# A change to a kernel

A Trainium2 kernel in Tile. Each change is traced through the code before it is run; then its result is given, and at the end why.

## The inputs

From the reference program:

~~~python
D_MODEL = 1024
BATCH = 1
SEQ = 256
DEPTH = 2
D_CONV = D_MODEL // 2
D_POOL = D_MODEL // 2
CONV_K = 31
POOL_WINDOWS = (2, 4, 8, 16)
N_POOL_GROUPS = len(POOL_WINDOWS)
POOL_GROUP = D_POOL // N_POOL_GROUPS
POOL_OUT_GROUP = D_MODEL // N_POOL_GROUPS
N_BRANCHES = 2
D_IN = 2 * D_CONV + D_POOL + N_BRANCHES * D_MODEL
N_EXPERT_GROUPS = 4
EXPERTS_PER_GROUP = 8
N_EXPERTS = N_EXPERT_GROUPS * EXPERTS_PER_GROUP
TOP_K = 2
D_EXPERT = D_MODEL // 4
N_MOD = 6
EPS = 1e-6
kernel_name = "hybrid_conformer_pool_hmoe_adaln"
_drawn_inputs = setup_inputs
def setup_inputs(seed: int = 0) -> dict:
    key = jax.random.key(seed)
    ks = jax.random.split(key, 24)
    f32 = jnp.float32
    nrm = lambda k, shape, scale: (jax.random.normal(k, shape, f32) * scale)
    return {
        "x": nrm(ks[0], (BATCH, SEQ, D_MODEL), 1.0),
        "c": nrm(ks[1], (BATCH, D_MODEL), 1.0),
        "mixer_norm_g": 1.0 + nrm(ks[2], (DEPTH, D_MODEL), 0.05),
        "w_ada": nrm(ks[3], (DEPTH, D_MODEL, N_MOD * D_MODEL), 0.5 * D_MODEL ** -0.5),
        "b_ada": nrm(ks[4], (DEPTH, N_MOD * D_MODEL), 0.02),
        "w_in": nrm(ks[5], (DEPTH, D_MODEL, D_IN), D_MODEL ** -0.5),
        "conv_w": nrm(ks[6], (DEPTH, CONV_K, D_CONV), CONV_K ** -0.5),
        "conv_b": nrm(ks[7], (DEPTH, D_CONV), 0.02),
        "conv_ln_g": 1.0 + nrm(ks[8], (DEPTH, D_CONV), 0.05),
        "conv_ln_b": nrm(ks[9], (DEPTH, D_CONV), 0.02),
        "w_conv_out": nrm(ks[10], (DEPTH, D_CONV, D_MODEL), D_CONV ** -0.5),
        "b_conv_out": nrm(ks[11], (DEPTH, D_MODEL), 0.02),
        "pool_w": nrm(ks[12], (DEPTH, N_POOL_GROUPS, POOL_GROUP, POOL_OUT_GROUP), POOL_GROUP ** -0.5),
        "pool_scale": 1.0 + nrm(ks[13], (DEPTH, D_MODEL), 0.1),
        "w_out": nrm(ks[14], (DEPTH, D_MODEL, D_MODEL), D_MODEL ** -0.5),
        "ffn_norm_g": 1.0 + nrm(ks[15], (DEPTH, D_MODEL), 0.05),
        "w_router_group": nrm(ks[16], (DEPTH, D_MODEL, N_EXPERT_GROUPS), D_MODEL ** -0.5),
        "b_router_group": nrm(ks[17], (DEPTH, N_EXPERT_GROUPS), 0.01),
        "w_router_expert": nrm(ks[18], (DEPTH, D_MODEL, N_EXPERTS), D_MODEL ** -0.5),
        "b_router_expert": nrm(ks[19], (DEPTH, N_EXPERTS), 0.01),
        "w_expert_gate": nrm(ks[20], (DEPTH, N_EXPERTS, D_MODEL, D_EXPERT), D_MODEL ** -0.5),
        "w_expert_up": nrm(ks[21], (DEPTH, N_EXPERTS, D_MODEL, D_EXPERT), D_MODEL ** -0.5),
        "w_expert_down": nrm(ks[22], (DEPTH, N_EXPERTS, D_EXPERT, D_MODEL), D_EXPERT ** -0.5),
        "final_norm_g": 1.0 + nrm(ks[23], (D_MODEL,), 0.05),
    }
def setup_inputs(seed=0):
    import zlib
    import numpy as np
    out = dict(_drawn_inputs(seed))
    spreads = {}
    factors = {'mixer_norm_g': 2.668,
     'conv_b': 5.169,
     'conv_ln_g': 3.905,
     'conv_ln_b': 7.336,
     'b_conv_out': 6.111,
     'b_router_group': 25.222,
     'b_router_expert': 19.291}
    for name, (base, spread) in spreads.items():
        noise = np.random.default_rng([zlib.crc32(name.encode()), seed]).standard_normal(out[name].shape)
        drawn = base * np.exp(spread * noise) if base else spread * noise
        out[name] = __import__('jax').numpy.asarray(drawn.astype(out[name].dtype))
    for name, factor in factors.items():
        out[name] = (out[name] * factor).astype(out[name].dtype)
    return out
~~~

## The kernel

This version passes the check below. Parts that the changes do not touch are left out, as marked.

~~~python
from contextlib import ExitStack
import concourse.bass as bass
import concourse.tile as tile
from concourse import mybir
from concourse._compat import with_exitstack
F32 = mybir.dt.float32
F32R = mybir.dt.float32r
BF = mybir.dt.bfloat16
I32 = mybir.dt.int32
U32 = mybir.dt.uint32
AF = mybir.ActivationFunctionType
OP = mybir.AluOpType
AX = mybir.AxisListType
E = mybir.EngineType
PSUM = bass.MemoryType.PSUM
P = 128
D = 1024
KC = D // P
SEQ = 256
TT = SEQ // P
DEPTH = 2
DCONV = 512
CONV_K = 31
WINDOWS = (2, 4, 8, 16)
NG = 4
EPG = 8
NE = NG * EPG
DE = 256
EPS = 1e-6
CAP = 64
SPC = 256
NCHUNK = NE * CAP // SPC
RING = 13
NSLOT = RING + 2
RC = 8 + NE
BIG = 3.0e38
TAPS1, TAPS2 = 7, 6
ON_DVE = {0, 2, 4, 6, 8, 30, 32, 34, 36, 38}
@with_exitstack
def trunk(ctx, tc, x, c, mixer_norm_g, w_ada, b_ada, w_in, conv_w, conv_b, conv_ln_g, conv_ln_b,
          w_conv_out, b_conv_out, pool_w, pool_scale, w_out, ffn_norm_g,
          w_router_group, b_router_group, w_router_expert, b_router_expert,
          w_expert_gate, w_expert_up, w_expert_down, final_norm_g, out):
    nc = tc.nc
    cst = ctx.enter_context(tc.tile_pool(name="cst", bufs=1))
    ring = ctx.enter_context(tc.tile_pool(name="ring", bufs=RING))
    work = ctx.enter_context(tc.tile_pool(name="work", bufs=1))
    two = ctx.enter_context(tc.tile_pool(name="two", bufs=2))
    psA = ctx.enter_context(tc.tile_pool(name="psA", bufs=2, space=PSUM))
    psB = ctx.enter_context(tc.tile_pool(name="psB", bufs=2, space=PSUM))
    psT = ctx.enter_context(tc.tile_pool(name="psT", bufs=1, space=PSUM))
    psD = ctx.enter_context(tc.tile_pool(name="psD", bufs=3, space=PSUM))
    def pa(shape):
        return psA.tile(shape, F32, name="pa", tag="pa")
    def pb(shape):
        return psB.tile(shape, F32, name="pb", tag="pb")
    def pt(shape):
        return psT.tile(shape, F32, name="pt", tag="pt")
    def pd(shape):
        return psD.tile(shape, F32, name="pd", tag="pd")
    stream = []
    order = {}
    ordinal = []
    tiles = {}
    small = []
    extra = {}
    state = {"issued": 0, "done": -1, "mixers": -1}
    def plan(key, src, shape, slot=None):
        order[key] = len(stream)
        ordinal.append((ordinal[-1] if ordinal else 0) + (slot is None))
        stream.append((key, src, shape, slot))
    def trickle():
        if small:
            dst, src = small.pop(0)
            nc.sync.dma_start(out=dst, in_=src)
    def fits(i):
        key, _, _, slot = stream[i]
        if slot is None:
            return ordinal[i] - (ordinal[state["done"]] if state["done"] >= 0 else 0) <= RING
        return extra.get(slot, -1) <= state["done"] and state["mixers"] >= key[1]
    def issue():
        while state["issued"] < len(stream) and fits(state["issued"]):
            key, src, (a, b), slot = stream[state["issued"]]
            if slot is None:
                t = ring.tile([P, 2048], F32, name="wt", tag="wt")
            else:
                t = work.tile([P, 2048], F32, name="wx", tag=slot)
                extra[slot] = state["issued"]
            v = t[:, :a * b].rearrange("p (a b) -> p a b", b=b)
            nc.sync.dma_start(out=v, in_=src)
            tiles[key] = v
            state["issued"] += 1
            trickle()
    def need(*keys):
        return [tiles[k] for k in keys]
    def done(key):
        state["done"] = max(state["done"], order[key])
        issue()
    def plan_ada(l, m):
        v = w_ada[l].rearrange("(p k) n -> p k n", k=KC)
        for i in range(4):
            plan(("ada", l, m, i), v[:, 2 * i:2 * i + 2, m * D:(m + 1) * D], (2, D))
    def plan_in(l, g):
        v = w_in[l].rearrange("(p k) n -> p k n", k=KC)
        for i in range(2):
            if g < 2:
                c = g * 512 + i * 256
                yield ("in", l, g, i), v[:, :, c:c + 256], (KC, 256)
            else:
                yield ("in", l, g, i), v[:, 4 * i:4 * i + 4, g * 512:(g + 1) * 512], (4, 512)
    def plan_out(l):
        for nm, w, n in (("co", w_conv_out, 2), ("wo", w_out, 4)):
            v = w[l].rearrange("(j p) n -> p j n", p=P)
            for i in range(n):
                plan((nm, l, i), v[:, 2 * i:2 * i + 2, :], (2, D))
    def plan_pair(l, e):
        ents = []
        for nm, w in (("eg", w_expert_gate), ("eu", w_expert_up)):
            for j in range(2):
                ents.append(((nm, l, e + j), w[l, e + j].rearrange("(p k) h -> p k h", k=KC), (KC, DE)))
        for j in range(2):
            ents.append((("ed", l, e + j), w_expert_down[l, e + j].rearrange("(j p) n -> p j n", p=P), (2, D)))
        for i, (key, src, shape) in enumerate(ents):
            q = 3 * e + i
            slot = {RING: "X0", RING + 1: "wh"}.get(q % NSLOT) if q < 3 * NE - NSLOT else None
            plan(key, src, shape, slot)
    groups = [1, 0, 2, 5, 6, 3, 4]
    pre = {0: [(0, 0), (0, 1)], 1: []}
    fill = {0: {1: [(0, 2)]}, 1: {0: [(1, 2)]}}
    in_seq = {}
    late = {l: [(l, 3), (l, 4)] for l in range(DEPTH)}
    post = {0: [(0, 5), (1, 0), (1, 1)], 1: [(1, 5)]}
    for l in range(DEPTH):
        for a in pre[l]:
            plan_ada(*a)
        ents = [e for g in groups for e in plan_in(l, g)]
        ents[1], ents[2] = ents[2], ents[1]
        in_seq[l] = [e[0] for e in ents]
        for n, e in enumerate(ents):
            plan(*e)
            for a in fill[l].get(n, []):
                plan_ada(*a)
            if n == 12:
                plan(("pw", l), pool_w[l].rearrange("g c o -> c g o"), (4, 256))
        for a in late[l]:
            plan_ada(*a)
        plan_out(l)
        for a in post[l]:
            plan_ada(*a)
        for e in range(0, NE, 2):
            plan_pair(l, e)
    cT = cst.tile([P, KC], F32, name="cT")
    nc.scalar.dma_start(out=cT, in_=c[0].rearrange("(p k) -> p k", k=KC))
    xs = cst.tile([P, TT, D], F32, name="xs")
    for tt in range(TT):
        nc.scalar.dma_start(out=xs[:, tt, :], in_=x[0, tt * P:(tt + 1) * P, :])
    ident = cst.tile([P, P], F32, name="ident")
    ones = cst.tile([P, P], F32, name="ones")
    tri = cst.tile([P, P], BF, name="tri")
    onesb = cst.tile([P, P], BF, name="onesb")
    Q = cst.tile([P, 2, P], F32, name="Q")
    jmp = work.tile([P, P], I32, name="jmp", tag="xn")
    nc.gpsimd.iota(jmp, pattern=[[1, P]], base=0, channel_multiplier=-1)
    nc.vector.tensor_scalar(ident, jmp, 0.0, None, op0=OP.is_equal)
    nc.vector.tensor_scalar(tri, jmp, 0.0, None, op0=OP.is_gt)
    nc.vector.memset(ones, 1.0)
    nc.vector.memset(onesb, 1.0)
    nc.vector.memset(Q, 0.0)
    for j in range(4):
        nc.vector.memset(Q[32 * j:32 * j + 1, j // 2, :], 1.0)
    io32c = cst.tile([P, NE], F32, name="io32c")
    iog = cst.tile([P, NG, EPG], F32, name="iog")
    eb = cst.tile([P, NE], BF, name="eb")
    io32 = cst.tile([P, NE], F32, name="io32")
    io256 = cst.tile([P, SPC], F32, name="io256")
    ioch = cst.tile([P, NCHUNK], F32, name="ioch")
    for t, n, step in ((io32c, NE, CAP), (io32, NE, 1), (io256, SPC, 1), (ioch, NCHUNK, SPC)):
        nc.gpsimd.iota(t, pattern=[[step, n]], base=CAP if t is io32c else 0, channel_multiplier=0,
                       allow_small_or_imprecise_dtypes=True)
    nc.gpsimd.iota(iog, pattern=[[1, NG], [0, EPG]], base=0, channel_multiplier=0,
                   allow_small_or_imprecise_dtypes=True)
    nc.vector.tensor_scalar(eb, io32, float(CAP) / P, None, op0=OP.mult)
    mhalf = cst.tile([P, 2], F32, name="mhalf")
    nc.vector.memset(mhalf, -0.5)
    deps = cst.tile([P, 1], F32, name="deps")
    nc.vector.memset(deps, EPS)
    rc16 = cst.tile([P, 4, 16], F32, name="rc16")
    io16 = cst.tile([P, 16], F32, name="io16")
    nc.gpsimd.iota(io16, pattern=[[1, 16]], base=1, channel_multiplier=0,
                   allow_small_or_imprecise_dtypes=True)
    for gi, w in enumerate(WINDOWS):
        nc.vector.tensor_scalar(rc16[:, gi, :], io16, float(w), None, op0=OP.min)
    nc.vector.reciprocal(rc16, rc16)
    cact = cst.tile([P, KC], F32, name="cact")
    cb = cst.tile([P, KC, 32], F32, name="cb")
    nc.scalar.activation(cact, cT, AF.Silu)
    nc.vector.tensor_copy(cb, cact[:, :, None].to_broadcast([P, KC, 32]))
    L = [{} for _ in range(DEPTH)]
    def small_ada(l):
        s = L[l]
        s["bcol"] = cst.tile([P, 6, KC], F32, name=f"bcol{l}")
        small.append((s["bcol"], b_ada[l].rearrange("(m p k) -> p m k", p=P, k=KC)))
        for nm, v in (("mg", mixer_norm_g), ("fg", ffn_norm_g)):
            s[nm] = cst.tile([P, KC], F32, name=f"{nm}{l}")
            small.append((s[nm], v[l].rearrange("(p k) -> p k", k=KC)))
        for nm in ("A1", "B1", "A2", "B2"):
            s[nm] = cst.tile([P, KC], F32, name=f"{nm}{l}")
    def small_mix(l):
        s = L[l]
        rt = work.tile([P, 2 * P + D], F32, name="rows", tag="hT")
        rows = rt[:, :2 * P].rearrange("p (a c) -> p a c", c=P)
        nc.gpsimd.memset(rows, 0.0)
        s["brow"] = rt[:, 2 * P:]
        for z in (0, 64):
            small.append((s["brow"][z:z + 1, :], b_ada[l:l + 1, 2 * D:3 * D]))
        small.append((rows[:124, 0, :], conv_w[l].rearrange("k (j c) -> (k j) c", c=P)))
        o = 0
        for v in (conv_b, conv_ln_g, conv_ln_b, b_conv_out, pool_scale):
            n = v.shape[1] // P
            small.append((rows[o:o + n, 1, :], v[l].rearrange("(j c) -> j c", c=P)))
            o += n
        s["wr"] = wr = work.tile([P, KC, RC], F32, name="wr")
        nc.gpsimd.memset(wr, 0.0)
        small.append((wr[:, :, :NG], w_router_group[l].rearrange("(p k) g -> p k g", k=KC)))
        small.append((wr[:, :, EPG:], w_router_expert[l].rearrange("(p k) g -> p k g", k=KC)))
        s["br"] = work.tile([P, RC], F32, name="br")
        nc.gpsimd.memset(s["br"], -BIG)
        small.append((s["br"][:, :NG], b_router_group[l:l + 1, :].to_broadcast([P, NG])))
        small.append((s["br"][:, EPG:], b_router_expert[l:l + 1, :].to_broadcast([P, NE])))
        s["rows"] = rows
    def vec_cols(l):
        s = L[l]
        p = pt([P, 2, P])
        for i in range(2):
            nc.tensor.transpose(p[:, i, :], s["rows"][:, i, :], ident)
        col = work.tile([P, 152], F32, name="cols")
        nc.vector.tensor_copy(col[:, :124], p[:, 0, :124])
        nc.vector.tensor_copy(col[:, 124:], p[:, 1, :28])
        s["cw"] = col[:, :124].rearrange("p (k j) -> p k j", j=4)
        s["cb"], s["lg"], s["lb"] = (col[:, i:i + 4] for i in (124, 128, 132))
        s["bo"], s["ps"] = (col[:, i:i + 8] for i in (136, 144))
    def halves(v, h):
        return v.rearrange("p (m k) -> p m k", k=KC)[:, :, 4 * h:4 * h + 4]
    pending = []
    def flush(keep=None):
        held = []
        while pending:
            m, f = pending.pop(0)
            if m == keep:
                held.append((m, f))
            else:
                f()
        pending.extend(held)
    def ada(l, m):
        ada_mm(l, m)
        flush()
    def ada_mm(l, m):
        for _ in ada_gen(l, m):
            pass
    def ada_gen(l, m):
        s = L[l]
        row = m in (2, 5)
        ps = pd([P, 512])
        for i in range(4):
            w, = need(("ada", l, m, i))
            for a in range(2):
                for h in range(2):
                    j = 64 * h + 32 * a
                    nc.tensor.matmul(ps[j:j + 32, :], cb[:, 2 * i + a, :], halves(w[:, a, :], h),
                                     start=i == 0, stop=i == 3)
                    yield
            done(("ada", l, m, i))
        part = two.tile([P, 512], F32, name="part", bufs=3)
        nc.scalar.copy(part, ps)
        if row:
            pv = part.rearrange("p (m k) -> p m k", k=4)
            for h in range(2):
                r = slice(64 * h, 64 * h + 1)
                nc.gpsimd.tensor_tensor(pv[r], pv[r], halves(s["brow"][r], h), op=OP.add)
        def fin():
            if row:
                s["g1" if m == 2 else "g2"] = g = work.tile([P, D], F32, name="gb")
                for h in range(2):
                    p = pd([P, 512])
                    nc.tensor.matmul(p, Q[:, h, :], part, start=True, stop=True)
                    nc.scalar.copy(halves(g, h), p)
                return
            p = pt([P, 4, P])
            pk = part.rearrange("p (m k) -> p k m", k=4)
            for k in range(4):
                nc.tensor.transpose(p[:, k, :], pk[:, k, :], ident)
            nm = {0: "B1", 1: "A1", 3: "B2", 4: "A2"}[m]
            nc.vector.tensor_reduce(out=s[nm].rearrange("p (h k) -> p k h", h=2),
                                    in_=p[:, :, ::32].rearrange("p k (h a) -> p k h a", h=2), axis=AX.X, op=OP.add)
            nc.vector.tensor_tensor(s[nm], s[nm], s["bcol"][:, m, :], op=OP.add)
            if nm[0] == "A":
                nc.vector.scalar_tensor_tensor(s[nm], s[nm], 1.0, s["mg" if nm == "A1" else "fg"],
                                               op0=OP.add, op1=OP.mult)
        pending.append((m, fin))
    def square(tt, h, dst, ss):
        hs = slice(h * 512, (h + 1) * 512)
        nc.scalar.activation(dst[:, hs], xs[:, tt, hs], AF.Square, scale=float(D) ** -0.5, accum_out=ss[:, h:h + 1])
    def rms_scale(tt, dst, ss=None):
        if ss is None:
            ss = two.tile([P, 2], F32, name="ss")
            for h in range(2):
                square(tt, h, dst, ss)
        sm = two.tile([P, 1], F32, name="sm")
        nc.vector.scalar_tensor_tensor(sm, ss[:, 0:1], ss[:, 1:2], deps, op0=OP.add, op1=OP.add)
        rs = two.tile([P, 1], F32, name="rs", bufs=4)
        nc.gpsimd.tensor_tensor(rs, sm, mhalf[:, :1], op=OP.pow)
        return rs
    def rms(tt, dst):
        nc.vector.tensor_scalar(dst, xs[:, tt, :], rms_scale(tt, dst), None, op0=OP.mult)
    def transposes(tt, xn, hT, A, B):
        v = xn[:, tt, :].rearrange("p (m k) -> p k m", k=KC)
        for h in range(2):
            p = (pa if h == 0 else pb)([P, 4, P])
            for kk in range(4):
                nc.tensor.transpose(p[:, kk, :], v[:, 4 * h + kk, :], ident)
# ... lines 321 to 328 left out
    def mm3(o, ah, al, bh, bl, start, stop):
        nc.tensor.matmul(o, ah, bh, start=start, stop=False, skip_group_check=True)
        nc.tensor.matmul(o, ah, bl, start=False, stop=False, skip_group_check=True)
        nc.tensor.matmul(o, al, bh, start=False, stop=stop, skip_group_check=True)
    def mixer(l, mix):
        s = L[l]
        xn = work.tile([P, TT, D], F32, name="xn")
        hT = work.tile([P, 2, KC, SEQ], F32R, name="hhl", tag="big")
        for tt in range(TT):
            rms(tt, xn[:, tt, :])
        for h in range(2):
            ft = (mix, work)[h].tile([P, TT, 4, P], F32, name="hf", tag=("acc", "t1")[h])
            for tt in range(TT):
                v = xn[:, tt, :].rearrange("p (m k) -> p k m", k=KC)
                ts = slice(tt * P, (tt + 1) * P)
                p = (pa if h == 0 else pb)([P, 4, P])
                f = ft[:, tt]
                for kk in range(4):
# ... lines 347 to 353 left out
                        nc.vector.tensor_scalar(f[:, kk, :], p[:, kk, :], s["A1"][:, k:k + 1], s["B1"][:, k:k + 1],
                                                op0=OP.mult, op1=OP.add)
# ... lines 356 to 358 left out
        vpad = work.tile([P, 4, 30 + SEQ], F32, name="vpad")
        upad = work.tile([P, 4, 16 + SEQ], F32, name="upad", tag="gb")
        nc.gpsimd.memset(vpad[:, :, :30], 0.0)
        nc.gpsimd.memset(upad[:, :, :16], 0.0)
        sg = work.tile([P, 4, SEQ], F32, name="sg", tag="t1")
        acc = mix.tile([P, 4, SEQ], F32, name="acc")
        st = {}
        seq = in_seq[l] + [("co", l, i) for i in range(2)] + [("wo", l, i) for i in range(4)]
        bufs = [tuple(work.tile([P, 2, 1024], F32R, name=nm, tag=tag) for nm, tag in pair)
                for pair in ((("whi0", "xn"), ("wlo0", "wl0")), (("whi1", "wh"), ("wlo1", "wl1")))]
        sp = {}
        def do_split(n, hf):
            if n >= len(seq):
                return
            w = tiles[seq[n]]
            b = w.shape[2] // 2
            hi, lo = sp[n, hf] = [t[:, hf, :].rearrange("p (a b) -> p a b", b=b) for t in bufs[n % 2]]
            wv = w[:, :, hf * b:(hf + 1) * b]
            nc.scalar.copy(hi, wv)
            eng = nc.vector if 2 * n + hf in ON_DVE else nc.gpsimd
            eng.tensor_tensor(lo, wv, hi.bitcast(F32), op=OP.subtract)
            if hf:
                done(seq[n])
        def mms(n, hf):
            hi, lo = sp.pop((n, hf))
            if n < 4:
# ... lines 385 to 417 left out
        def conv(q):
            c = 0 if q < 4 else min(TAPS1 * (q - 4), 26) if q < 8 else 26 + TAPS2 * (q - 8)
            d = 0 if q < 4 else min(TAPS1 * (q - 3), 26) if q < 8 else 26 + TAPS2 * (q - 7)
            for t, j in taps[c:26 if q == 7 else d]:
                src = vpad[:, j, t:t + SEQ]
                w = s["cw"][:, t, j:j + 1]
                if t == 0:
                    nc.vector.tensor_scalar(acc[:, j, :], src, w, s["cb"][:, j:j + 1], op0=OP.mult, op1=OP.add)
                else:
                    nc.vector.scalar_tensor_tensor(acc[:, j, :], src, w, acc[:, j, :], op0=OP.mult, op1=OP.add)
        n16 = 16 + SEQ
        def pw_of(i):
            return st["pw"][:, 3:7] if i % 2 else st["pw"][:, 0:4]
        def pool_sum(i):
            if i == 0:
                st["pw"] = work.tile([P, 7, n16], F32, name="pw", tag="hT")
            prev = pw_of(i - 1) if i else upad
            d = 1 << i
            lo = (1, 3, 7, 16)[i]
            nc.gpsimd.tensor_tensor(pw_of(i)[:, i:, lo:], prev[:, i:, lo:], prev[:, i:, lo - d:n16 - d], op=OP.add)
        def pool_mean(i):
            if i == 0:
                st["pooled"] = work.tile([P, 4, SEQ], F32, name="pooled", tag="t1")
            cur = pw_of(i)
            nc.vector.scalar_tensor_tensor(st["pooled"][:, i, 16:], cur[:, i, 32:], 1.0 / WINDOWS[i], upad[:, i, 32:],
                                           op0=OP.mult, op1=OP.subtract)
            f = two.tile([P, 16], F32, name="f16")
            nc.vector.tensor_tensor(f, cur[:, i, 16:32], rc16[:, i, :], op=OP.mult)
            nc.vector.tensor_tensor(st["pooled"][:, i, :16], f, upad[:, i, 16:32], op=OP.subtract)
        def pool_out(m2):
            pw = tiles["pw", l]
            p = pd([P, 2, SEQ])
            for q in range(2):
                nc.tensor.matmul(p[:, q, :], pw[:, m2, q * P:(q + 1) * P], st["pooled"][:, m2, :],
                                 start=True, stop=True)
            for q in range(2):
                m = 2 * m2 + q
                nc.vector.scalar_tensor_tensor(st["mixed"][:, m, :], p[:, q, :], s["ps"][:, m:m + 1],
                                               st["mixed"][:, m, :], op0=OP.mult, op1=OP.mult)
        def ln_a():
            pm = pd([P, SEQ])
            for j in range(4):
                nc.tensor.matmul(pm, ones, acc[:, j, :], start=j == 0, stop=j == 3)
            nc.vector.scalar_tensor_tensor(acc, pm[:, None, :].to_broadcast([P, 4, SEQ]), -1.0 / DCONV, acc,
                                           op0=OP.mult, op1=OP.add)
            sq = work.tile([P, 4, SEQ], F32, name="sq", tag="vpad")
            nc.scalar.activation(sq, acc, AF.Square)
            st["sq"] = sq
        def ln_b():
            pv = pt([P, TT])
            for tt in range(TT):
                for j in range(4):
                    nc.tensor.matmul(pv[:, tt:tt + 1], st["sq"][:, j, tt * P:(tt + 1) * P], ones[:, :1],
                                     start=j == 0, stop=j == 3)
            ve = two.tile([P, TT], F32, name="ve")
            nc.vector.tensor_scalar(ve, pv, 1.0 / DCONV, EPS, op0=OP.mult, op1=OP.add)
            rs = two.tile([P, TT], F32, name="rs2")
            nc.gpsimd.tensor_tensor(rs, ve, mhalf, op=OP.pow)
            rb = work.tile([P, TT, P], F32, name="rb", tag="vpad")
            for tt in range(TT):
                nc.vector.tensor_scalar(rb[:, tt, :], ones, rs[:, tt:tt + 1], None, op0=OP.mult)
            st["rb"] = rb
        def ln_c():
            pr = pd([P, SEQ])
            for tt in range(TT):
                nc.tensor.matmul(pr[:, tt * P:(tt + 1) * P], st["rb"][:, tt, :], ident, start=True, stop=True)
            nc.vector.tensor_tensor(acc, acc, pr[:, None, :].to_broadcast([P, 4, SEQ]), op=OP.mult)
            ah = work.tile([P, 4, SEQ], F32R, name="ah", tag="vpad")
            al = work.tile([P, 4, SEQ], F32R, name="al", tag="t1")
            for j in range(4):
                nc.scalar.activation(acc[:, j, :], acc[:, j, :], AF.Silu, bias=s["lb"][:, j:j + 1],
                                     scale=s["lg"][:, j:j + 1])
                nc.scalar.copy(ah[:, j, :], acc[:, j, :])
                nc.vector.tensor_tensor(al[:, j, :], acc[:, j, :], ah[:, j, :].bitcast(F32), op=OP.subtract)
            st["ah"], st["al"] = ah, al
        with tc.manual_schedule(engines={E.PE, E.DVE, E.Activation, E.Pool}):
            for n in range(2):
                for hf in range(2):
                    do_split(n, hf)
            for n in range(14):
                if n == 6:
                    st["mixed"] = work.tile([P, 8, SEQ], F32, name="mixed", tag="X0")
                if n == 10:
                    st["ga"] = work.tile([P, 8, SEQ], F32, name="ga", tag="hT")
                for hf in range(2):
                    mms(n, hf)
                    if n == 0 and hf == 1:
                        vec_cols(l)
                    if n == 11:
                        for m2 in (2 * hf, 2 * hf + 1):
                            pool_out(m2)
                        if hf:
                            done(("pw", l))
                    if n == 13:
                        (ln_b, ln_c)[hf]()
                    conv(2 * n + hf)
                    if hf == 0 and 7 <= n <= 10:
                        pool_mean(n - 7)
                    do_split(n + 2, hf)
                    if hf == 0 and 6 <= n <= 9:
                        pool_sum(n - 6)
                if n == 12:
                    ln_a()
                evac(n)
                if n % 2:
                    flush(2 if n < 11 else None)
                for a in fill[l].get(n, []):
                    ada_mm(*a)
                if n == 7 and l + 1 < DEPTH:
                    small_ada(l + 1)
            for a in late[l]:
                ada_mm(*a)
            mhl = work.tile([P, 2, 8, SEQ], F32R, name="mhl", tag="big")
            ah, al = st["ah"], st["al"]
            cps = [(pa if q % 2 == 0 else pb)([P, 2, SEQ]) for q in range(4)]
            mt4 = mix.tile([P, 4, SEQ], F32, name="mt4", tag="acc")
            def mixed(m2):
                for q in (2 * m2, 2 * m2 + 1):
                    t = mt4[:, q % 4, :]
                    nc.vector.scalar_tensor_tensor(t, cps[q // 2][:, q % 2, :], s["bo"][:, q:q + 1], st["ga"][:, q, :],
                                                   op0=OP.add, op1=OP.mult)
                    nc.gpsimd.tensor_tensor(t, st["mixed"][:, q, :], t, op=OP.add)
                for q in (2 * m2, 2 * m2 + 1):
                    t = mt4[:, q % 4, :]
                    nc.scalar.copy(mhl[:, 0, q, :], t)
                    nc.vector.tensor_tensor(mhl[:, 1, q, :], t, mhl[:, 0, q, :].bitcast(F32), op=OP.subtract)
            for i in range(2):
                for m in range(8):
                    hi, lo = sp[14 + i, m // 4]
                    ms = slice(m % 4 * P, (m % 4 + 1) * P)
                    for jj in range(2):
                        j = 2 * i + jj
                        mm3(cps[m // 2][:, m % 2, :], hi[:, jj, ms], lo[:, jj, ms], ah[:, j, :], al[:, j, :],
                            j == 0 and m % 2 == 0, j == 3)
                    if i == 1 and m in (1, 4):
                        mixed(m // 2 if m == 1 else 1)
                    if m % 4 == 3:
                        do_split(16 + i, m // 4)
                if i == 0:
                    flush()
            ps = [[pd([P, 512]), pd([P, 512])], [pd([P, 512]), pt([P, 512])]]
            def out_mm(i, tt, hs=range(2)):
                ts = slice(tt * P, (tt + 1) * P)
                for h in hs:
                    hi, lo = sp[16 + i, h]
                    for mm in range(2):
                        m = 2 * i + mm
                        mm3(ps[tt][h], mhl[:, 0, m, ts], mhl[:, 1, m, ts], hi[:, mm, :], lo[:, mm, :], m == 0, m == 7)
            def out_add(tt, hs=range(2)):
                for h in hs:
                    hs = slice(h * 512, (h + 1) * 512)
                    t = two.tile([P, 512], F32, name="ot", tag="part", bufs=3)
                    nc.vector.tensor_tensor(t, ps[tt][h], s["g1"][:, hs], op=OP.mult)
                    nc.vector.tensor_tensor(xs[:, tt, hs], xs[:, tt, hs], t, op=OP.add)
            for i in range(2):
                mixed(i + 2)
                for tt in range(TT):
                    out_mm(i, tt)
                    if tt == 1:
                        do_split(18 + i, 0)
                        do_split(18 + i, 1)
            router_prep(l)
        return out_mm, out_add
    def router_prep(l):
        s = L[l]
        b2 = work.tile([P, KC, RC], F32, name="b2", tag="t1")
        nc.vector.tensor_tensor(b2, s["wr"], s["B2"][:, :, None].to_broadcast([P, KC, RC]), op=OP.mult)
        b2s = two.tile([P, RC], F32, name="b2s", bufs=1)
        nc.vector.tensor_reduce(out=b2s, in_=b2.rearrange("p k e -> p e k"), axis=AX.X, op=OP.add)
        p = pd([P, RC])
        nc.tensor.matmul(p, ones, b2s, start=True, stop=True)
        s["lb2"] = work.tile([P, RC], F32, name="lb2")
        nc.vector.tensor_tensor(s["lb2"], p, s["br"], op=OP.add)
        nc.vector.tensor_tensor(s["wr"], s["wr"], s["A2"][:, :, None].to_broadcast([P, KC, RC]), op=OP.mult)
    def route(l, moe, out_mm, out_add):
        s = L[l]
        xT = work.tile([P, KC, SEQ], F32, name="xT", tag="hT")
        xhl = work.tile([P, 2, TT, D], F32R, name="xhl", tag="big")
        scr = work.tile([P, TT, D], F32, name="scr", tag="xn")
        rtile = work.tile([P, 4 * (30 + SEQ)], F32, name="rtile", tag="vpad")
        rtop = [0]
        def rt(name, shape, dt=F32):
            n = 1
            for d in shape[1:]:
                n *= d
            w = n // 2 if dt == BF else n
            v = rtile[:, rtop[0]:rtop[0] + w]
            rtop[0] += w
            if dt != F32:
                v = v.bitcast(dt)
            return v.rearrange(*{2: ("p a -> p a",), 3: ("p (a b) -> p a b",), 4: ("p (a b c) -> p a b c",)}[len(shape)],
                               **dict(zip("abc"[:len(shape) - 2], shape[1:-1])))
        lg = rt("lg", [P, TT, RC])
        gm = rt("gm", [P, TT, 8])
# ... lines 612 to 618 left out
        O = rt("O", [P, TT, 2, NE])
# ... lines 620 to 623 left out
        slot = rt("slot", [P, TT, 2])
        G2 = work.tile([P, 2, TT, SPC], F32R, name="G2", tag="t1")
        rss = []
        rp = []
        gens = [ada_gen(*a) for a in post[l]]
        def fill(n):
            while n and gens:
                if next(gens[0], 0) == 0:
                    gens.pop(0)
                else:
                    n -= 1
        sss = [two.tile([P, 2], F32, name="ss") for _ in range(TT)]
        tps, rps = {}, {}
        def trans(tt):
            v = xs[:, tt, :].rearrange("p (m k) -> p k m", k=KC)
            tps[tt] = [pa([P, 4, P]), pb([P, 4, P])]
            for h in range(2):
                for kk in range(4):
                    nc.tensor.transpose(tps[tt][h][:, kk, :], v[:, 4 * h + kk, :], ident)
        def evac(tt):
            ts = slice(tt * P, (tt + 1) * P)
            nc.scalar.copy(xT[:, :4, ts], tps[tt][0])
            nc.vector.tensor_copy(xT[:, 4:, ts], tps[tt][1])
        def xn_hi(tt, a):
            if a:
                nc.scalar.copy(xhl[:, 0, tt, :], scr[:, tt, :])
            else:
                nc.scalar.activation(scr[:, tt, :], xs[:, tt, :], AF.Identity, scale=rss[tt])
        def xn_lo(tt, h):
            hs = slice(h * 512, (h + 1) * 512)
            nc.gpsimd.tensor_tensor(xhl[:, 1, tt, hs], scr[:, tt, hs], xhl[:, 0, tt, hs].bitcast(F32), op=OP.subtract)
        def router(tt):
            p = rps[tt] = pa([P, RC])
            for k in range(KC):
                nc.tensor.matmul(p, xT[:, k, tt * P:(tt + 1) * P], s["wr"][:, k, :], start=k == 0, stop=k == KC - 1)
        def topk_a(tt):
            p = rps[tt]
            nc.vector.scalar_tensor_tensor(lg[:, tt, :], p, rss[tt], s["lb2"], op0=OP.mult, op1=OP.add)
            nc.vector.max(out=gm[:, tt, :], in_=lg[:, tt, :EPG])
            nc.vector.max_index(out=gx[:, tt, :], in_max=gm[:, tt, :], in_values=lg[:, tt, :EPG])
            nc.vector.tensor_copy(gi[:, tt:tt + 1], gx[:, tt, 0:1])
            nc.vector.tensor_scalar(pen[:, tt, :], iog.rearrange("p g e -> p (g e)"), gi[:, tt:tt + 1], -BIG,
                                    op0=OP.not_equal, op1=OP.mult)
        def topk_b(tt):
            nc.vector.tensor_tensor(lm[:, tt, :], lg[:, tt, EPG:], pen[:, tt, :], op=OP.add)
            nc.vector.max(out=em[:, tt, :], in_=lm[:, tt, :])
            nc.vector.max_index(out=ex[:, tt, :], in_max=em[:, tt, :], in_values=lm[:, tt, :])
            nc.vector.tensor_copy(ei[:, tt, :], ex[:, tt, 0:2])
            nc.vector.tensor_tensor(O[:, tt], io32[:, None, :].to_broadcast([P, 2, NE]),
                                    ei[:, tt, :, None].to_broadcast([P, 2, NE]), op=OP.is_equal)
            nc.vector.tensor_tensor(O12[:, tt, :], O[:, tt, 0], O[:, tt, 1], op=OP.add)
        def count(tt):
            rp.append(pb([P, NE]))
            nc.tensor.matmul(rp[tt], onesb, eb, start=True, stop=False)
            for t2 in range(tt):
                nc.tensor.matmul(rp[tt], onesb, O12[:, t2, :], start=False, stop=False)
            nc.tensor.matmul(rp[tt], tri, O12[:, tt, :], start=False, stop=True)
        def place(tt):
            nc.vector.tensor_tensor(ov[:, tt, :], rp[tt], io32c, op=OP.is_ge)
            nc.vector.scalar_tensor_tensor(px[:, tt, :], ov[:, tt, :], 4096.0, rp[tt], op0=OP.mult, op1=OP.add)
            nc.vector.tensor_tensor(po[:, tt], O[:, tt], px[:, tt, None, :].to_broadcast([P, 2, NE]), op=OP.mult)
            nc.vector.tensor_reduce(out=slot[:, tt, :], in_=po[:, tt], axis=AX.X, op=OP.add)
            onehot(G2[:, 0], tt, slot[:, tt, :])
# ... lines 687 to 705 left out
        s["brow"] = work.tile([P, D], F32, name="brow", tag="wl1")
# ... lines 707 to 734 left out
    def onehot(G, tt, sl):
        nc.vector.tensor_scalar(G[:, tt, :], io256, sl[:, 0:1], None, op0=OP.is_equal)
        nc.vector.scalar_tensor_tensor(G[:, tt, :], io256, sl[:, 1:2], G[:, tt, :].bitcast(F32),
                                       op0=OP.is_equal, op1=OP.add)
# ... lines 739 to 754 left out
        nc.vector.tensor_tensor(slc, r["slot"][:, :, :, None].to_broadcast([P, TT, 2, NCHUNK]),
                                ioch[:, None, None, :].to_broadcast([P, TT, 2, NCHUNK]), op=OP.subtract)
# ... lines 757 to 767 left out
        wt = rt("wt", [P, TT, 2])
        nc.vector.tensor_tensor(wt, pe, dn.to_broadcast([P, TT, 2]), op=OP.mult)
# ... lines 770 to 777 left out
        for tt in range(TT):
# ... lines 779 to 784 left out
    def overflow(l, r, moe):
# ... lines 786 to 788 left out
        with tc.If(flag > 0):
            xn = work.tile([P, TT, D], F32, name="xo", tag="wl1")
            hT = work.tile([P, KC, SEQ], F32, name="hT")
# ... lines 792 to 795 left out
            for e in range(NE):
                ps = [pb([P, 2, DE]) for _ in range(TT)]
                for i, wsrc in enumerate((w_expert_gate, w_expert_up)):
                    w = work.tile([P, KC, DE], F32, name="wgu", tag="wl1")
# ... lines 800 to 804 left out
                wd = work.tile([P, 2, D], F32, name="wd", tag="wl1")
                nc.gpsimd.dma_start(out=wd, in_=w_expert_down[l, e].rearrange("(j p) n -> p j n", p=P))
                for tt in range(TT):
                    p = ps[tt]
                    sl = moe.tile([P, DE], F32, name="sl")
# ... lines 810 to 816 left out
                    aT = moe.tile([P, 2, P], F32, name="aT")
                    nc.vector.tensor_copy(aT, q)
                    for n in range(2):
# ... lines 820 to 823 left out
                        t = two.tile([P, 512], F32, name="ot", tag="part", bufs=3)
                        nc.vector.tensor_tensor(t, o, s["g2"][:, ns], op=OP.mult)
                        nc.vector.tensor_tensor(xs[:, tt, ns], xs[:, tt, ns], t, op=OP.add)
    def experts(l, r, moe):
# ... lines 828 to 831 left out
        def chunk(ch):
            if ch < NCHUNK:
                Gs[ch] = r["G2"][:, ch % 2]
                XTs[ch] = work.tile([P, KC, SPC], F32, name="XT", tag=f"wl{ch % 2}")
                for tt in range(TT):
                    if ch:
                        onehot(Gs[ch], tt, r["slc"][:, tt, :, ch])
# ... lines 839 to 856 left out
                    nc.vector.tensor_scalar(XTs[ch][:, k, :], p[:, kk, :], s["A2"][:, k:k + 1], s["B2"][:, k:k + 1],
                                            op0=OP.mult, op1=OP.add)
        def prep_a(b):
            if b >= nb:
                return
            G, so = Gs[b // 2], (b % 2) * P
            q = pt([P, TT, P])
            for tt in range(TT):
                nc.tensor.transpose(q[:, tt, :], G[:, tt, so:so + P].bitcast(F32), ident)
            GTs[b] = moe.tile([P, TT, P], F32R, name="GT", bufs=2)
            nc.vector.tensor_copy(GTs[b], q)
        def prep_b(b):
            if b >= nb:
                return
            G, so = Gs[b // 2], (b % 2) * P
            w = pt([P, 1])
            for tt in range(TT):
                for j in range(2):
                    nc.tensor.matmul(w[64 * j:64 * j + 64, :], G[:, tt, so + 64 * j:so + 64 * j + 64].bitcast(F32),
                                     r["comb"][:, tt, 2 * b + j:2 * b + j + 1], start=tt == 0, stop=tt == TT - 1)
            wss[b] = moe.tile([P, 1], F32, name="ws", bufs=2)
            nc.vector.tensor_copy(wss[b], w)
        def scatter(b, part):
            if b < 0:
                return
            h, tt = divmod(part, 2)
            hs = slice(h * 512, (h + 1) * 512)
            o = pd([P, 512])
            nc.tensor.matmul(o, GTs[b][:, tt, :], ys[b][0][:, hs], start=True, stop=False)
            nc.tensor.matmul(o, GTs[b][:, tt, :], ys[b][1][:, hs], start=False, stop=True)
            nc.vector.tensor_tensor(xs[:, tt, hs], xs[:, tt, hs], o, op=OP.add)
        def down(b, n):
            wd = need(*(("ed", l, 2 * b + j) for j in range(2)))
            ns = slice(n * 512, (n + 1) * 512)
            o = pd([P, 512])
            for h in range(2):
                for j in range(2):
                    nc.tensor.matmul(o[64 * j:64 * j + 64, :], aTs[b][:, h, 64 * j:64 * j + 64], wd[j][:, h, ns],
                                     start=h == 0, stop=h == 1)
            yh, yl = ys[b]
            y = two.tile([P, 512], F32, name="y", tag="part", bufs=3)
            nc.vector.tensor_tensor(y, o, s["g2"][:, ns], op=OP.mult)
            nc.scalar.copy(yh[:, ns], y)
            nc.vector.tensor_tensor(yl[:, ns], y, yh[:, ns].bitcast(F32), op=OP.subtract)
        aTs = {}
        def blocks():
          with tc.manual_schedule(engines={E.PE}):
            for b in range(nb):
# ... lines 905 to 910 left out
                XT = XTs[b // 2]
                for i, nm in enumerate(("eg", "eu")):
                    w = need(*((nm, l, 2 * b + j) for j in range(2)))
                    for k in range(KC):
                        for j in range(2):
                            nc.tensor.matmul(p[64 * j:64 * j + 64, i, :], XT[:, k, so + 64 * j:so + 64 * j + 64],
                                             w[j][:, k, :], start=k == 0, stop=k == KC - 1)
                    done((nm, l, 2 * b + 1))
                    if b == 0:
                        if nm == "eg":
                            prep_b(0)
                        else:
                            r["fill"](100)
                            flush()
                            prep_a(0)
                sl = moe.tile([P, DE], F32, name="sl", bufs=1)
# ... lines 927 to 930 left out
                scatter(b - 1, 1)
                q = pt([P, 2, P])
                for h in range(2):
                    nc.tensor.transpose(q[:, h, :], sl[:, h * P:(h + 1) * P], ident)
                aTs[b] = moe.tile([P, 2, P], F32, name="aT", bufs=1)
# ... lines 936 to 939 left out
                prep_a(b + 1)
                yhl = work.tile([P, 2, D], F32R, name="yhl", tag="xn")
                ys[b] = (yhl[:, 0, :], yhl[:, 1, :])
                down(b, 0)
                prep_b(b + 1)
                down(b, 1)
                done(("ed", l, 2 * b + 1))
                if b == 5 and l + 1 < DEPTH:
                    small_mix(l + 1)
                if l + 1 == DEPTH and b in (5, 9):
                    final_gain(b)
            for part in range(4):
                scatter(nb - 1, part)
        chunk(0)
        for kp in range(4):
            gather(0, kp)
        weights(l, r)
        return blocks
    fin_g = {}
    def final_gain(b):
        if b == 5:
            fz = work.tile([P, 2, D], F32, name="fz", tag="hT")
            fin_g["row"], fin_g["b"] = fz[:, 0, :], fz[:, 1, :]
            nc.gpsimd.memset(fin_g["row"], 0.0)
            nc.scalar.dma_start(out=fin_g["row"][0:1, :], in_=final_norm_g.rearrange("(a n) -> a n", a=1))
        else:
            for h in range(2):
                p = pd([P, 512])
                nc.tensor.matmul(p, Q[:, 0, :], fin_g["row"][:, h * 512:(h + 1) * 512], start=True, stop=True)
                nc.scalar.copy(fin_g["b"][:, h * 512:(h + 1) * 512], p)
    small_ada(0)
    small_mix(0)
    issue()
    for l in range(DEPTH):
        for a in pre[l]:
            ada(*a)
        with tc.tile_pool(name=f"mix{l}", bufs=1) as mix:
            outs = mixer(l, mix)
        with tc.tile_pool(name=f"moe{l}", bufs=1) as moe:
# ... lines 979 to 982 left out
    xn = work.tile([P, TT, D], F32, name="xn")
    for tt in range(TT):
        rs = rms_scale(tt, xn[:, tt, :])
        for h in range(2):
            hs = slice(h * 512, (h + 1) * 512)
            nc.vector.scalar_tensor_tensor(xn[:, tt, hs], xs[:, tt, hs], rs, fin_g["b"][:, hs], op0=OP.mult, op1=OP.mult)
            nc.sync.dma_start(out=out[0, tt * P:(tt + 1) * P, hs], in_=xn[:, tt, hs])
_INS = ['x', 'c', 'mixer_norm_g', 'w_ada', 'b_ada', 'w_in', 'conv_w', 'conv_b', 'conv_ln_g', 'conv_ln_b',
# ... lines 991 to 993 left out
_OUTS = [((1, SEQ, D), 'float32')]
def kernel(**inputs):
# ... lines 996 to 1000 left out
    for name in _INS:
        a = _np.ascontiguousarray(inputs[name])
        arrays[f"in_{name}_dram"] = a
        args.append(nc.dram_tensor(f"in_{name}_dram", a.shape, mybir.dt.from_np(a.dtype), kind="ExternalInput").ap())
    for i, (shape, dtype) in enumerate(_OUTS):
        dt = mybir.dt.from_np(_np.dtype(dtype))
        args.append(nc.dram_tensor(f"out_{i}_dram", shape, dt, kind="ExternalOutput").ap())
# ... lines 1008 to 1012 left out
~~~

## The check

Each version is built for the chip and then run in the instruction-level simulator with its race detector on. The run must end, and the outputs must be finite and agree with the reference within bounds. A version can fail by a data race, a semaphore race, a deadlock, NaN or inf, wrong values, a read of memory that it has not written, or a refusal by the build. The simulator fills memory that was never written with NaN and refuses most reads of bytes that still belong to an earlier tile. Tile gives a tile its slot at its first write; tiles of one tag take their slots in the order in which the code first writes them, while other ready work may be reordered; a deadlock over slots is found when the kernel is built.

## Change 1, to the kernel above

~~~diff
--- before.py
+++ after.py
@@ -34,6 +34,8 @@
 NSLOT = RING + 2
 RC = 8 + NE
 BIG = 3.0e38
+LF = (4, 3, 3, 2)
+CF = (2, 2, 0, 0, 3, 3, 3, 3)
 TAPS1, TAPS2 = 7, 6
 ON_DVE = {0, 2, 4, 6, 8, 30, 32, 34, 36, 38}
 @with_exitstack
@@ -93,8 +95,11 @@
             trickle()
     def need(*keys):
         return [tiles[k] for k in keys]
+    finished = set()
     def done(key):
-        state["done"] = max(state["done"], order[key])
+        finished.add(key)
+        while state["done"] + 1 < len(stream) and stream[state["done"] + 1][0] in finished:
+            state["done"] += 1
         issue()
     def plan_ada(l, m):
         v = w_ada[l].rearrange("(p k) n -> p k n", k=KC)
@@ -112,7 +117,7 @@
         for nm, w, n in (("co", w_conv_out, 2), ("wo", w_out, 4)):
             v = w[l].rearrange("(j p) n -> p j n", p=P)
             for i in range(n):
-                plan((nm, l, i), v[:, 2 * i:2 * i + 2, :], (2, D))
+                yield (nm, l, i), v[:, 2 * i:2 * i + 2, :], (2, D)
     def plan_pair(l, e):
         ents = []
         for nm, w in (("eg", w_expert_gate), ("eu", w_expert_up)):
@@ -128,7 +133,7 @@
     pre = {0: [(0, 0), (0, 1)], 1: []}
     fill = {0: {1: [(0, 2)]}, 1: {0: [(1, 2)]}}
     in_seq = {}
-    late = {l: [(l, 3), (l, 4)] for l in range(DEPTH)}
+    late = {l: {("co", l, 0): [(l, 3)], ("co", l, 1): [(l, 4)]} for l in range(DEPTH)}
     post = {0: [(0, 5), (1, 0), (1, 1)], 1: [(1, 5)]}
     for l in range(DEPTH):
         for a in pre[l]:
@@ -142,9 +147,10 @@
                 plan_ada(*a)
             if n == 12:
                 plan(("pw", l), pool_w[l].rearrange("g c o -> c g o"), (4, 256))
-        for a in late[l]:
-            plan_ada(*a)
-        plan_out(l)
+        for e in plan_out(l):
+            plan(*e)
+            for a in late[l].get(e[0], []):
+                plan_ada(*a)
         for a in post[l]:
             plan_ada(*a)
         for e in range(0, NE, 2):
@@ -242,14 +248,14 @@
     def halves(v, h):
         return v.rearrange("p (m k) -> p m k", k=KC)[:, :, 4 * h:4 * h + 4]
     pending = []
-    def flush(keep=None):
+    def flush(keep=None, bank=None):
         held = []
         while pending:
             m, f = pending.pop(0)
             if m == keep:
                 held.append((m, f))
             else:
-                f()
+                f(bank or pt)
         pending.extend(held)
     def ada(l, m):
         ada_mm(l, m)
@@ -277,7 +283,7 @@
             for h in range(2):
                 r = slice(64 * h, 64 * h + 1)
                 nc.gpsimd.tensor_tensor(pv[r], pv[r], halves(s["brow"][r], h), op=OP.add)
-        def fin():
+        def fin(bank):
             if row:
                 s["g1" if m == 2 else "g2"] = g = work.tile([P, D], F32, name="gb")
                 for h in range(2):
@@ -285,7 +291,7 @@
                     nc.tensor.matmul(p, Q[:, h, :], part, start=True, stop=True)
                     nc.scalar.copy(halves(g, h), p)
                 return
-            p = pt([P, 4, P])
+            p = bank([P, 4, P])
             pk = part.rearrange("p (m k) -> p k m", k=4)
             for k in range(4):
                 nc.tensor.transpose(p[:, k, :], pk[:, k, :], ident)
@@ -293,6 +299,42 @@
             nc.vector.tensor_reduce(out=s[nm].rearrange("p (h k) -> p k h", h=2),
                                     in_=p[:, :, ::32].rearrange("p k (h a) -> p k h a", h=2), axis=AX.X, op=OP.add)
             nc.vector.tensor_tensor(s[nm], s[nm], s["bcol"][:, m, :], op=OP.add)
+            if nm[0] == "A":
+                nc.vector.scalar_tensor_tensor(s[nm], s[nm], 1.0, s["mg" if nm == "A1" else "fg"],
+                                               op0=OP.add, op1=OP.mult)
+        pending.append((m, fin))
+    def ada_dve(l, m):
+        s = L[l]
+        row = m in (2, 5)
+        acc = [two.tile([P, 512], F32, name="part", bufs=3).rearrange("p (m k) -> p m k", k=4) for _ in range(2)]
+        for i in range(4):
+            w, = need(("ada", l, m, i))
+            for a in range(2):
+                k = 2 * i + a
+                for h in range(2):
+                    if k or h:
+                        yield
+                    src = halves(w[:, a, :], h)
+                    if k == 0:
+                        nc.vector.tensor_scalar(acc[h], src, cact[:, k:k + 1], None, op0=OP.mult)
+                    else:
+                        nc.vector.scalar_tensor_tensor(acc[h], src, cact[:, k:k + 1], acc[h], op0=OP.mult, op1=OP.add)
+            done(("ada", l, m, i))
+        def fin(bank):
+            if row:
+                s["g1" if m == 2 else "g2"] = g = work.tile([P, D], F32, name="gb")
+                for h in range(2):
+                    r = slice(64 * h, 64 * h + 1)
+                    nc.gpsimd.tensor_tensor(acc[h][r], acc[h][r], halves(s["brow"][r], h), op=OP.add)
+                    p = pd([P, 512])
+                    nc.tensor.matmul(p, ones, acc[h].rearrange("p m k -> p (m k)"), start=True, stop=True)
+                    nc.scalar.copy(halves(g, h), p)
+                return
+            p = bank([P, KC])
+            for k in range(KC):
+                nc.tensor.matmul(p[:, k:k + 1], acc[k // 4][:, :, k % 4], ones[:, :1], start=True, stop=True)
+            nm = {0: "B1", 1: "A1", 3: "B2", 4: "A2"}[m]
+            nc.vector.tensor_tensor(s[nm], p, s["bcol"][:, m, :], op=OP.add)
             if nm[0] == "A":
                 nc.vector.scalar_tensor_tensor(s[nm], s[nm], 1.0, s["mg" if nm == "A1" else "fg"],
                                                op0=OP.add, op1=OP.mult)
@@ -490,6 +532,12 @@
                 nc.scalar.copy(ah[:, j, :], acc[:, j, :])
                 nc.vector.tensor_tensor(al[:, j, :], acc[:, j, :], ah[:, j, :].bitcast(F32), op=OP.subtract)
             st["ah"], st["al"] = ah, al
+        gens = [ada_dve(*a) for v in late[l].values() for a in v]
+        def step(n):
+            while n and gens:
+                n -= 1
+                if next(gens[0], 0) == 0:
+                    gens.pop(0)
         with tc.manual_schedule(engines={E.PE, E.DVE, E.Activation, E.Pool}):
             for n in range(2):
                 for hf in range(2):
@@ -514,6 +562,8 @@
                     if hf == 0 and 7 <= n <= 10:
                         pool_mean(n - 7)
                     do_split(n + 2, hf)
+                    if n > 11:
+                        step(LF[2 * n - 24 + hf])
                     if hf == 0 and 6 <= n <= 9:
                         pool_sum(n - 6)
                 if n == 12:
@@ -525,8 +575,6 @@
                     ada_mm(*a)
                 if n == 7 and l + 1 < DEPTH:
                     small_ada(l + 1)
-            for a in late[l]:
-                ada_mm(*a)
             mhl = work.tile([P, 2, 8, SEQ], F32R, name="mhl", tag="big")
             ah, al = st["ah"], st["al"]
             cps = [(pa if q % 2 == 0 else pb)([P, 2, SEQ]) for q in range(4)]
@@ -553,6 +601,8 @@
                         mixed(m // 2 if m == 1 else 1)
                     if m % 4 == 3:
                         do_split(16 + i, m // 4)
+                    if m % 2:
+                        step(CF[4 * i + m // 2])
                 if i == 0:
                     flush()
             ps = [[pd([P, 512]), pd([P, 512])], [pd([P, 512]), pt([P, 512])]]
@@ -573,6 +623,10 @@
                 mixed(i + 2)
                 for tt in range(TT):
                     out_mm(i, tt)
+                    if i == 0:
+                        step((2, 100)[tt])
+                    elif tt == 0:
+                        flush(bank=pa)
                     if tt == 1:
                         do_split(18 + i, 0)
                         do_split(18 + i, 1)
@@ -915,7 +969,8 @@
                         for j in range(2):
                             nc.tensor.matmul(p[64 * j:64 * j + 64, i, :], XT[:, k, so + 64 * j:so + 64 * j + 64],
                                              w[j][:, k, :], start=k == 0, stop=k == KC - 1)
-                    done((nm, l, 2 * b + 1))
+                    for j in range(2):
+                        done((nm, l, 2 * b + j))
                     if b == 0:
                         if nm == "eg":
                             prep_b(0)
@@ -943,7 +998,8 @@
                 down(b, 0)
                 prep_b(b + 1)
                 down(b, 1)
-                done(("ed", l, 2 * b + 1))
+                for j in range(2):
+                    done(("ed", l, 2 * b + j))
                 if b == 5 and l + 1 < DEPTH:
                     small_mix(l + 1)
                 if l + 1 == DEPTH and b in (5, 9):
~~~

### Trace

1. The hunks, in order.
 - `LF`, `CF`: step counts for the late adaLN work.
 - `done`: `max(...)` becomes a contiguous prefix over `finished`. It touches `fits`, the ring tag "wt" (13 slots), "X0"/"wh", and `trickle`.
 - `plan_out` yields. `late` is a dict. The stream becomes co0, ada3 (4 tiles), co1, ada4 (4 tiles), wo0..wo3.
 - `flush(keep, bank)` calls `f(bank or pt)`, and `fin(bank)` matches it.
 - `ada_dve`: two "part" tiles (tag of 3 slots) accumulated on DVE, then a `[P, KC]` PSUM tile in `bank`.
 - mixer: `gens`, `step`, calls at n=12, 13, in the co loop and in the out loop. `ada_mm` for `late` is removed. `flush(bank=pa)` is new.
 - experts: `done` is called for both j.

2. Prefix `done`: does every stream key ever get finished? A missing one would freeze the prefix, and `tiles[k]` would then be a KeyError. Ada keys are finished in `ada_gen` or `ada_dve`. in/co/wo keys are finished in `do_split`, called for 0..3, then n+2 up to 15, then 16, 17, 18, 19; that is all 20 of `seq`. `("pw", l)` is finished at n=11, hf=1. Expert keys eg, eu and ed are finished for both j by the two new loops. No key is left out.

3. Is each tile issued before its `need`, now that the prefix may lag?
 - Start: done=-1, so 13 tiles go out: ada00, ada01, in0, in1 and three of ada02. The `pre` calls finish the first eight, which releases more.
 - Layer 0, n=0 and n=1: in2 and in3 are split while ada02 is unfinished, so the prefix rests at in1. in3 lies 4+2=6 beyond it, below 13. `ada_mm(0, 2)` at n=1 then lets it jump.
 - Layer 1: ada12 follows in0, and in2 at n=0 lies 6 beyond in0. That is also enough.
 - pw follows in12. The prefix waits there from n=10 to n=11, hf=1, where `done(("pw", l))` precedes `do_split(13, 1)`. co0 is 3 beyond in12.

4. The late part by hand. Each `ada_dve` has 16 operations. It yields before every one but the first, so 16 `next` calls finish it, one operation each. `yield` gives None, and `None == 0` is false, so only exhaustion pops the generator.
 - LF gives 4+3+3+2=12 calls. CF for i=0 adds 2+2, so generator (l,3) ends at i=0, m=3 with 16.
 - `flush()` at the end of i=0 runs its `fin` on pt.
 - CF for i=1 gives 12 to (l,4). After `out_mm(0, 0)` come 2 more, and `step(100)` completes 16. `flush(bank=pa)` follows at i=1, tt=0.
 - Tiles: at n=12, hf=0 the prefix is in13. co0 is +1, ada3 +2..+5, co1 +6, ada4 +7..+10, wo0 +11. All are issued.
 - With co1 done and ada4 unfinished the prefix is co1; wo0..wo3 are +5..+8. `do_split(16)` and `do_split(17)` find their tiles. `step(100)` comes before `do_split(18, 0)`.

5. Can the prefix starve the experts? After wo3 the stream holds 12 post tiles in layer 0, then eg0, eg1, eu0, eu1. At b=0, eu is needed before `r["fill"](100)`, and finished eg keys no longer move the prefix past unfinished ada tiles. eu1 is position 16 past wo3, so at least 3 of the 12 post tiles must be consumed by then. How many are consumed in route is in left-out lines.
 If position 3 is consumed in time, 16-3=13 satisfies `<= RING`. Layer 1 has only 4 post tiles.

6. Ring slots: a ring tile is now issued only when the tile 13 ordinals earlier lies in the finished prefix, so all its readers are already in the code. That is stricter than before. For "X0"/"wh", expert keys finish in stream order (eg, eu, ed by block), so after the fill the prefix equals the old maximum.

7. `trickle`: do small loads still precede their readers? Fifteen are queued at the start and 13 leave with the first `issue()`; the other two leave with the next issues, during `pre`. Three from `small_ada(1)` at n=7 follow later issues, well before block 0's `flush`. Twelve from `small_mix(1)` at b=5 have ten more blocks of six tiles.

8. "part" has 3 slots. The part of (l,2) is held until `flush(None)` at n=11, before the first step at n=12. Generator (l,3) takes two, read last by its `fin` at the end of i=0. Generator (l,4) first writes at i=1, m=1, after that flush. Its two are free after `fin` at i=1, tt=0. `out_add`'s "ot" comes after mixer. At most two are live from n=12 on, so no wait reaches forward in the manual order.

9. PSUM: why pa in the second flush? pt is held by `ps[1][1]` from `out_mm(0, 1)` to `out_add`, so pt would have waited on later work. pa has two slots, held by cps[0] and cps[2]. `mixed(0)` reads cps[0] at i=1, m=1; `mixed(2)` reads cps[2] at out i=0. Both reads come earlier in DVE order than the fin at i=1. The pt use in the first flush comes after ln_b's `pv` is read and before `ps[1][1]` is first written. `router_prep` taking a pd bank is unchanged, and the new work takes no pd there.

10. Values of `fin`: acc[h][p, m, kk] holds, over the eight k, w at row p*8+k times cact[p, k], for column m*8+4h+kk. The matmul with `acc[k // 4][:, :, k % 4]` stationary (128 columns, step 4) and `ones[:, :1]` sums over p into p[m, k], which is the layout of `bcol[:, m, :]` and of `B2`/`A2`. The eight matmuls share a bank, each with start and stop. The Trainium skill's PSUM page says the first-matmul flag clears status bits, not data, so earlier columns survive. All operands are fp32; the sum reads one PSUM input on DVE.

11. DVE operands: `src` is [P,128,4] with step 8, acc is contiguous, and the scalar is `cact[:, k:k+1]`, written at the start and never reused. The in-place form overlaps exactly, and all operands start at partition 0. The first operation (k=0) for each h writes acc without reading it, so no unwritten bytes are read.

12. Ordering of results: B2 is made at the first flush and A2 at i=1, tt=0; `router_prep` reads both afterwards. The PE matmuls of each `fin` wait for DVE work that stands earlier in DVE's order, so no cross-engine cycle appears. The row branch of `ada_dve` is never taken, as `late` holds only m=3 and 4. Tile makes the semaphores for every new access.

13. Weighing: no fault was found. The riskiest point is the lagging prefix at expert block 0, closed by `<= RING` if route's left-out lines consume at least 3 of the 12 post tiles. The riskiest new access is the second `fin` in pa, closed by `mixed(i + 2)` at i=0 having read cps[2]. The forecast is a pass, with left-out route lines as the remaining doubt.

Verdict before the run: it passes the check (chance of passing: 86 in 100).

### Result

The version passed the check.

## Why change 1 passed

A near version deadlocked:

~~~text
DeadlockException: Deadlock detected!
Tile wr_5404 (needed by I-5405, InstMemset from kernel.py::229) is waiting for a slot of tag 'wr' (without tag= or offset=, a tile's tag is its name) of pool 'work' (bufs=1); all of that tag's slots are held by wr_137.
Tile br_5406 (needed by I-5407, InstMemset from kernel.py::233) is waiting for a slot of tag 'br' (without tag= or offset=, a tile's tag is its name) of pool 'work' (bufs=1); all of that tag's slots are held by br_139.
Tile wx_2064 (needed by I-2065, InstDMACopy from kernel.py::92) is waiting for a slot of tag 'wh' of pool 'work' (bufs=1); all of that tag's slots are held by whi1_326.
[cut]
~~~

From that version to this one:

~~~diff
--- before.py
+++ after.py
@@ -249,5 +249,5 @@
         return v.rearrange("p (m k) -> p m k", k=KC)[:, :, 4 * h:4 * h + 4]
     pending = []
-    def flush(keep=None):
+    def flush(keep=None, bank=None):
         held = []
         while pending:
@@ -256,5 +256,5 @@
                 held.append((m, f))
             else:
-                f()
+                f(bank or pt)
         pending.extend(held)
     def ada(l, m):
@@ -284,5 +284,5 @@
                 r = slice(64 * h, 64 * h + 1)
                 nc.gpsimd.tensor_tensor(pv[r], pv[r], halves(s["brow"][r], h), op=OP.add)
-        def fin():
+        def fin(bank):
             if row:
                 s["g1" if m == 2 else "g2"] = g = work.tile([P, D], F32, name="gb")
@@ -292,5 +292,5 @@
                     nc.scalar.copy(halves(g, h), p)
                 return
-            p = pt([P, 4, P])
+            p = bank([P, 4, P])
             pk = part.rearrange("p (m k) -> p k m", k=4)
             for k in range(4):
@@ -321,5 +321,5 @@
                         nc.vector.scalar_tensor_tensor(acc[h], src, cact[:, k:k + 1], acc[h], op0=OP.mult, op1=OP.add)
             done(("ada", l, m, i))
-        def fin():
+        def fin(bank):
             if row:
                 s["g1" if m == 2 else "g2"] = g = work.tile([P, D], F32, name="gb")
@@ -331,5 +331,5 @@
                     nc.scalar.copy(halves(g, h), p)
                 return
-            p = pt([P, KC])
+            p = bank([P, KC])
             for k in range(KC):
                 nc.tensor.matmul(p[:, k:k + 1], acc[k // 4][:, :, k % 4], ones[:, :1], start=True, stop=True)
@@ -627,5 +627,5 @@
                         step((2, 100)[tt])
                     elif tt == 0:
-                        flush()
+                        flush(bank=pa)
                     if tt == 1:
                         do_split(18 + i, 0)
~~~

The place most easily broken is the flush at `i` = 1, `tt` = 0, which runs the `fin` of (l,4) inside `manual_schedule`, where PE keeps code order. `psT` has `bufs=1`, and `ps[1][1]` is a `pt` tile, first written by `out_mm(0, 1)`. It still awaits `out_mm(1, 1)` and the later calls before `out_add` reads it.

`flush(bank=pa)` with `p = bank([P, KC])` keeps it right. `psA` has two slots, held by `cps[0]` and `cps[2]`. `mixed(0)`, at `i` = 1, `m` = 1, is the last read of `cps[0]`, so a slot is free.

The near version wrote `flush()` and `p = pt([P, KC])`. The `fin` matmul then needs the slot of `ps[1][1]`, whose remaining matmuls stand behind it on PE: a cycle.

The printed message names only likely consequences. `whi1_326` is read by `out_mm` calls that never run, which blocks `wx_2064`. `wr_137` and `br_139` wait for layer 0's router work, which blocks `wr_5404` and `br_5406`. The `pt` pair is likely in the cut part. The rule comes from the code: one slot and a fixed PE order.

On a chip. No chip run of this version is shown, and a pass in the simulator leaves that open.

The trace in hindsight. The forecast was right. Step 9 decided it: it asks "why pa in the second flush?" and answers that `pt` is held until `out_add`, which explains the near version's deadlock.

Step 13 names a true read but not the one needed where it says "closed by `mixed(i + 2)` at i=0 having read cps[2]": the new tile is the third in a two-slot pool, so one free slot suffices, and `mixed(0)` had already freed that of `cps[0]`.

Step 2 is false where it has `do_split` "called for 0..3" first: the opening loop `for n in range(2)` splits only 0 and 1, and `do_split(n + 2, hf)` covers 2 to 15; the total of 20 is unchanged. Step 4 is false for the first half of wo0: `do_split(16 + i, m // 4)` at `i` = 0, `m` = 3 stands before the `step` that ends (l,3), so the prefix is then the third ada3 tile, not co1; wo0 is 7 beyond it and already issued.

The other recounts hold: 16 operations per generator, 12+2+2 and 12+2 then `step(100)`, 15 small loads, `eu1` at 16 past `wo3`.

Step 5 rested on the left-out parts of `route`; the result settles that doubt. Step 9's remark on the `pd` bank of `router_prep` rested on unchanged code.

To carry over. When work is moved into a fixed PE order and takes a tile from a one-slot PSUM pool, check whether the current holder still has matmuls or its last read behind that point; if so, one cure is a pool whose holder was last read earlier.
